# A change to a kernel

A Trainium2 kernel in raw Bass. Each change is traced through the code before it is run; then its result is given, and at the end why.

## The inputs

From the reference program:

~~~python
D_MODEL = 1024
BATCH = 1
SEQ = 512
DEPTH = 2
CTX_LEN = 256
GRID_W = 64
Q_BLOCK = 128
RET_CHUNK = 128
ROPE_BASE = 10000.0
NORM_EPS = 1e-6
N_MOD = 6
RET_HEADS = 4
RET_DK = 128
RET_DV = 256
RET_DECAY_START = 5.0
RET_BWD_OFFSET = 0.5
MLA_HEADS = 8
MLA_Q_RANK = 256
MLA_KV_RANK = 256
MLA_NOPE = 64
MLA_ROPE = 32
MLA_V = 128
GQA_HEADS = 8
GQA_KV_HEADS = 2
GQA_HD = 128
FFN_HIDDEN = ((8 * D_MODEL + 3 * 256 - 1) // (3 * 256)) * 256
RET_W = RET_HEADS * RET_DV
MLA_W = MLA_HEADS * MLA_V
GQA_W = GQA_HEADS * GQA_HD
N_BRANCH = 3
IN_SIZES = (
    RET_HEADS * RET_DK,
    RET_HEADS * RET_DK,
    RET_W,
    RET_W,
    MLA_Q_RANK,
    MLA_KV_RANK,
    MLA_ROPE,
    GQA_W,
    GQA_KV_HEADS * GQA_HD,
    GQA_KV_HEADS * GQA_HD,
    N_BRANCH * D_MODEL,
)
IN_DIM = sum(IN_SIZES)
kernel_name = 'hybrid_ret_mla_gqa_dit_trunk'
_drawn_inputs = setup_inputs
def setup_inputs(seed: int = 0) -> dict:
    key = jax.random.key(seed)
    ks = jax.random.split(key, 22)
    f32 = jnp.float32
    D = D_MODEL
    def normal(k, shape, s=1.0):
        return jax.random.normal(k, shape, f32) * s
    def dense(k, shape, fan_in, gain=1.0):
        return jax.random.normal(k, shape, f32) * (gain * fan_in ** -0.5)
    def norm_gain(k, shape):
        return 1.0 + 0.02 * jax.random.normal(k, shape, f32)
    return {
        'x': normal(ks[0], (BATCH, SEQ, D)),
        'c': normal(ks[1], (BATCH, D)),
        'ctx': normal(ks[2], (BATCH, CTX_LEN, D)),
        'c_ctx': normal(ks[3], (D,)),
        'w_mod': dense(ks[4], (DEPTH, D, N_MOD * D), D, 0.5),
        'b_mod': normal(ks[5], (DEPTH, N_MOD * D), 0.02),
        'g_mix': norm_gain(ks[6], (DEPTH, D)),
        'w_in': dense(ks[7], (DEPTH, D, IN_DIM), D),
        'g_mla_q': norm_gain(ks[8], (DEPTH, MLA_Q_RANK)),
        'g_mla_kv': norm_gain(ks[9], (DEPTH, MLA_KV_RANK)),
        'w_mla_qb': dense(ks[10], (DEPTH, MLA_Q_RANK, MLA_HEADS * (MLA_NOPE + MLA_ROPE)), MLA_Q_RANK),
        'w_mla_kvb': dense(ks[11], (DEPTH, MLA_KV_RANK, MLA_HEADS * (MLA_NOPE + MLA_V)), MLA_KV_RANK),
        'g_gqa_q': norm_gain(ks[12], (DEPTH, GQA_HD)),
        'g_gqa_k': norm_gain(ks[13], (DEPTH, GQA_HD)),
        'w_ret_o': dense(ks[14], (DEPTH, RET_W, D), RET_W),
        'w_mla_o': dense(ks[15], (DEPTH, MLA_W, D), MLA_W),
        'w_gqa_o': dense(ks[16], (DEPTH, GQA_W, D), GQA_W),
        'w_out': dense(ks[17], (DEPTH, D, D), D),
        'g_ffn': norm_gain(ks[18], (DEPTH, D)),
        'w_ffn_in': dense(ks[19], (DEPTH, D, 2 * FFN_HIDDEN), D),
        'w_ffn_out': dense(ks[20], (DEPTH, FFN_HIDDEN, D), FFN_HIDDEN),
        'g_final': norm_gain(ks[21], (D,)),
    }
def setup_inputs(seed=0):
    import zlib
    import numpy as np
    out = dict(_drawn_inputs(seed))
    spreads = {}
    factors = {'g_mix': 8.0,
     'g_mla_q': 8.0,
     'g_mla_kv': 8.0,
     'w_mla_qb': 2.944,
     'g_gqa_q': 8.0,
     'g_gqa_k': 8.0,
     'g_ffn': 6.684,
     'g_final': 2.743}
    for name, (base, spread) in spreads.items():
        noise = np.random.default_rng([zlib.crc32(name.encode()), seed]).standard_normal(out[name].shape)
        drawn = base * np.exp(spread * noise) if base else spread * noise
        out[name] = jnp.asarray(drawn.astype(out[name].dtype))
    for name, factor in factors.items():
        out[name] = (out[name] * factor).astype(out[name].dtype)
    return out
~~~

## The kernel

This version passes the check below. Parts that the changes do not touch are left out, as marked.

~~~python
from contextlib import ExitStack
import numpy as np
import concourse.bass as bass
from concourse import mybir
F32 = mybir.dt.float32
F32R = mybir.dt.float32r
ALU = mybir.AluOpType
ACT = mybir.ActivationFunctionType
AX = mybir.AxisListType
P = 128
D = 1024
LAT = 512
CTX = 256
TOK = LAT + CTX
DEPTH = 2
KT = D // P
# ... lines 17 to 19 left out
RET_HEADS, RET_DK, RET_DV = 4, 128, 256
MLA_HEADS, MLA_RANK, MLA_NOPE, MLA_ROPE, MLA_V = 8, 256, 64, 32, 128
MLA_QK = MLA_NOPE + MLA_ROPE
RKT = MLA_RANK // P
GQA_HEADS, GQA_KV, GQA_HD = 8, 2, 128
FFN = 2816
FT = FFN // P
GROUPS = [(0, 8), (8, 8), (16, 6)]
N_MOD = 6
EARLY = 2 * KT
CH = KT * P
O_RQ = 0
O_RK = O_RQ + RET_HEADS * RET_DK
# ... lines 33 to 35 left out
O_CKV = O_CQ + MLA_RANK
O_KR = O_CKV + MLA_RANK
O_GQ = O_KR + MLA_ROPE
O_GK = O_GQ + GQA_HEADS * GQA_HD
O_GV = O_GK + GQA_KV * GQA_HD
O_GATE = O_GV + GQA_KV * GQA_HD
G_LAYER = 2 * KT + 2 * RKT + 2
# ... lines 43 to 47 left out
def add(a, b, times=1):
# ... lines 49 to 51 left out
    return out
# ... lines 53 to 59 stand in the diff
    out = {name: nq for name in ("s_ready", "s_max", "s_nm", "s_exp")}
# ... lines 61 to 65 left out
    for part in parts:
# ... lines 67 to 70 left out
    def phase(kind, layer, turns, per, once=(), **args):
# ... lines 72 to 75 left out
    for layer in range(DEPTH):
        full = layer < DEPTH - 1
        nt = TOK if full else LAT
# ... lines 79 to 93 left out
        head = total({"chunk": 2, "free0": 3, "k_ready": 1}, PLAIN, PLAIN, ROPED)
# ... lines 95 to 138 left out
    def __init__(self, ph, i=0, end=False):
# ... lines 140 to 142 left out
    def v(self, name, k=0):
        per = self.per.get(name, 0)
        at = self.base.get(name, 0) + k
        return at + self.i * per if per else at
# ... lines 147 to 152 left out
        self.at, self.ka, self.nq, self.first = at, ka, nq, first
    def v(self, name, m):
        n = self.nq // 2 if name[0] == "y" else self.nq
        return self.at.v(name, self.ka * n + m + 1 + (0 if self.first else LAG.get(name, 0)))
# ... lines 157 to 166 left out
def build(nc, a):
    ctx = ExitStack()
    with ctx:
        def sb(name, shape, dt=F32):
            return ctx.enter_context(nc.sbuf_tensor(name, shape, dt))
        sems = {}
        def sem(name):
            if name not in sems:
                sems[name] = ctx.enter_context(nc.semaphore(name))
            return sems[name]
        at = (nc.sbuf_base + 31) // 32 * 32
# ... lines 178 to 180 left out
        at = (nc.sbuf_base + 31) // 32 * 32
# ... lines 182 to 186 left out
        kh, kl = sb("kh", [P, TOK], F32R), sb("kl", [P, TOK], F32R)
        qh, ql = sb("qh", [P, TOK], F32R), sb("ql", [P, TOK], F32R)
        q2h, q2l = sb("q2h", [P, TOK], F32R), sb("q2l", [P, TOK], F32R)
        vh, vl = sb("vh", [P, 2, TOK], F32R), sb("vl", [P, 2, TOK], F32R)
        tmp = sb("tmp", [P, 3, TOK])
        prob = sb("prob", [P, 4, TOK])
        pth, ptl = sb("pth", [P, 6, 2 * P], F32R), sb("ptl", [P, 6, 2 * P], F32R)
        rope = sb("rope", [P, 2, LAT])
        at = (nc.sbuf_base + 31) // 32 * 32
        fence = sb("fence", [P, DEC + 8])
        dec = nc.alloc_sbuf_tensor_at("dec", [P, DEC], F32, offset=at)
        k2h = nc.alloc_sbuf_tensor_at("k2h", [P, TOK], F32R, offset=at)
        k2l = nc.alloc_sbuf_tensor_at("k2l", [P, TOK], F32R, offset=at + 4 * TOK)
# ... lines 200 to 206 stand in the diff
        bmod = sb("bmod", [P, DEPTH, N_MOD * KT])
        cvec, csil = sb("cvec", [P, KT, 2]), sb("csil", [P, KT, 2])
# ... lines 209 to 214 left out
        ps = ctx.enter_context(nc.psum_tensor("ps", [P, 8 * LAT], F32))
        BANK = LAT
        def home(kind, i, k=0):
            def at(b):
# ... lines 219 to 221 left out
                return i + (n // 2 + GQA_HEADS // GQA_KV * (n % 2))
            return at
# ... lines 224 to 230 stand in the diff
        QSUM = TOK
        ROW = 5 * BANK
# ... lines 233 to 254 left out
        def _(act):
# ... lines 256 to 266 left out
                act.wait_ge(sem("v_stat"), at.v("v_stat", k + 1))
                act.activation(tmp[0:rows, 2, 0:nt], pair(AUX)[0:rows, 0:nt], ACT.Sqrt, bias=eps[0:rows, :],
                               scale=1.0 / n).then_inc(sem("v_std"), 1)
            def roped(at, kc, kv, kf, slot, dst, rows, r0, nt, scale=1.0, before=lambda: None):
                act.wait_ge(sem("product"), at.v("chunk", kc + 1))
                act.wait_ge(sem("v_lo"), at.v("v_lo", kv))
                act.activation(tmp[0:rows, 0, 0:nt], pair(slot)[0:rows, 0:nt], ACT.Copy,
                               scale=scale).then_inc(sem(f"free{slot}"), 1)
                before()
                act.wait_ge(sem("v_full"), at.v("v_full", kf + 1))
                act.activation(dst[r0:rows, 0:nt], tmp[r0:rows, 0, 0:nt], ACT.Copy).then_inc(sem("v_hi"), 1)
            def heads(ph):
                if ph["kind"].startswith("mla"):
                    return (lambda at, kp, par: mla_head(at, kp, par, ph["nt"])), lambda par: lambda n: MLA_QK ** -0.5
                return ((lambda at, kq, par: gqa_query(at, kq, par, ph["nt"], ph["layer"])),
                        lambda par: lambda n: qsc[:, par, n:n + 1])
# ... lines 283 to 307 left out
            def y_hi(c, b, home):
                col = 2 * P * (b % (c.nq // 2))
                act.wait_ge(sem("y_ready"), c.v("y_ready", b))
                act.activation(yh[:, bass.ds(home(b), 1), col:col + 2 * P], ps[:, OUTS:OUTS + 2 * P],
                               ACT.Copy).then_inc(sem("y_hi"), 1)
            def mla_head(at, kp, par, nt):
                def fill(n):
                    if n == 0:
# ... lines 316 to 326 stand in the diff
                            sem("e_hi"), 1)
                    if n == 3:
                        split(at, 2 * kp + 2)
                        plain(at, 2 * kp + 1, 0, vh[:, par, :])
                return fill
            def gqa_query(at, kq, par, nt, layer):
                col = layer * G_LAYER + 2 * KT + 2 * RKT
                def fill(n):
                    if n == 0:
                        split(at, kq + 1)
                    if n == 1:
                        act.wait_ge(sem("product"), at.v("chunk", kq + 1))
                        act.wait_ge(sem("v_lo"), at.v("v_lo", kq))
                        act.activation(tmp[:, 0, 0:nt], pair(0)[:, 0:nt], ACT.Copy, scale=gains[:, col:col + 1])
                        act.activation(tmp[:, 2, 0:nt], pair(0)[:, 0:nt], ACT.Square).then_inc(sem("free0"), 1)
                    if n == 3:
                        act.wait_ge(sem("v_stat"), at.v("v_stat", kq + 1))
                        act.activation(qsc[:, par, 0:nt // P], ps[:, QSUM:QSUM + nt // P], ACT.Sqrt,
                                       bias=eps[:, :], scale=1.0 / GQA_HD).then_inc(sem("v_std"), 1)
                        act.wait_ge(sem("v_full"), at.v("v_full", kq + 1))
                        act.activation(queries[par][0][:, 0:nt], tmp[:, 0, 0:nt], ACT.Copy).then_inc(
                            sem("v_hi"), 1)
                return fill
# ... lines 350 to 356 left out
            def root(at, n, nt):
                act.wait_ge(sem("sq_used"), at.v("sq_used", n))
                act.activation(tmp[:, 2, 0:nt], pair(AUX)[:, 0:nt], ACT.Sqrt, bias=eps[:, :],
                               scale=1.0 / D).then_inc(sem("n_std"), 1)
# ... lines 361 to 364 left out
                               ACT.Square).then_inc(sem("o_sq"), 1)
# ... lines 366 to 377 stand in the diff
                kind, layer, at, end = ph["kind"], ph["layer"], At(ph), At(ph, end=True)
# ... lines 379 to 406 left out
                elif kind == "mla_in":
                    if layer:
                        act.wait_ge(sem("x_out"), 16 * KT)
                    act.dma_start(rope[:, :, :], a["rope"][1]).then_inc(sem("tab_in"), 16)
                    for j, (nt_j, which) in enumerate(((TOK if layer < DEPTH - 1 else LAT, 0), (TOK, 1))):
# ... lines 412 to 415 left out
                                act.wait_ge(sem("v_lo"), at.v("v_lo", 2))
# ... lines 417 to 422 left out
                        for k in range(RKT):
                            act.wait_ge(sem("v_norm"), at.v("v_norm", 2 * j + k + 1))
                            act.activation(ranks[:, which, 0, k, 0:nt_j], tmp[:, k, 0:nt_j],
# ... lines 426 to 433 stand in the diff
                    fill = head(at, 0, 0)
# ... lines 435 to 446 left out
                    act.wait_ge(sem("free1"), at.v("free1"))
                    act.dma_start(rope[:, :, :], a["rope"][0]).then_inc(sem("tab_in"), 16)
# ... lines 449 to 451 left out
                        act.wait_ge(sem("v_lo"), at.v("v_lo", j))
                        act.activation(tmp[:, 0, :], pair(0)[:, :], ACT.Copy)
                        act.activation(tmp[:, 1, :], pair(0)[:, :], ACT.Square).then_inc(sem("free0"), 1)
                        split(at, 2 * j + 2)
                        act.wait_ge(sem("product"), at.v("chunk", 2 * j + 2))
                        act.activation(prob[:, 0, :], pair(1)[:, :], ACT.Copy).then_inc(sem("free1"), 1)
# ... lines 458 to 460 left out
                        act.wait_ge(sem("v_full"), at.v("v_full", j + 1))
                        act.activation(keys[j][0][:, :], tmp[:, 0, :], ACT.Copy).then_inc(sem("v_hi"), 1)
# ... lines 463 to 470 left out
                            act.wait_ge(sem("v_lo"), at.v("v_lo"))
                            act.wait_ge(sem("y_lo"), at.v("y_lo"))
                            act.wait_ge(sem("product"), t.v("chunk", c + 1))
                            act.wait_ge(sem("free1"), t.v("free1", k - 1))
                            act.activation(tmp[:, k, 0:nt], pair(0)[:, 0:nt],
                                           ACT.Sigmoid).then_inc(sem("free0"), 1)
# ... lines 477 to 480 left out
                    act.wait_ge(sem("free1"), at.v("free1"))
# ... lines 482 to 486 left out
                        act.wait_ge(sem("v_lo"), t.v("v_lo"))
# ... lines 488 to 494 left out
                        act.activation(tmp[:, 0, 0:nt], pair(0)[:, 0:nt], ACT.Copy).then_inc(sem("free0"), 1)
# ... lines 496 to 498 left out
                        act.wait_ge(sem("v_full"), t.v("v_full", 1))
                        act.activation(qh[:, 0:nt], tmp[:, 0, 0:nt], ACT.Copy).then_inc(sem("v_hi"), 1)
# ... lines 501 to 504 left out
                                act.wait_ge(sem("v_lo"), t.v("v_lo", 2))
# ... lines 506 to 523 left out
                        act.wait_ge(sem("v_stat"), t.v("v_stat", 1))
# ... lines 525 to 527 left out
                            act.wait_ge(sem("v_full"), t.v("v_full", 3 + e))
                            act.activation(yh[:, bass.ds(2 * i + e, 1), 0:nt], prob[:, e, 0:nt],
                                           ACT.Copy).then_inc(sem("v_hi"), 1)
# ... lines 531 to 569 left out
                            act.wait_ge(sem("free1"), t.v("free1", k - 1))
                            act.activation(tmp[:, k, 0:nt], pair(0)[:, 0:nt], ACT.Silu).then_inc(sem("free0"), 1)
                            split(t, 2 * k + 2)
                            act.wait_ge(sem("free1"), t.v("free1", k + 1))
# ... lines 574 to 581 left out
        def _(dve):
# ... lines 583 to 587 left out
            def plain(at, ke, slot, hi, lo, rows=P, nt=TOK):
                dve.wait_ge(sem("e_hi"), at.v("e_hi", ke + 1))
                dve.tensor_tensor(lo[0:rows, 0:nt], pair(slot)[0:rows, 0:nt], hi[0:rows, 0:nt].bitcast(F32),
                                  ALU.subtract).then_inc(sem(f"free{slot}"), 1)
            def rstd(at, k, nt):
# ... lines 593 to 612 stand in the diff
                for n in range(c.steps(last)):
                    if n < c.nq:
# ... lines 615 to 617 left out
                        dve.tensor_reduce(mx[:, n:n + 1], ps[:, s0:s0 + w], AX.X, ALU.max).then_inc(
# ... lines 619 to 641 left out
            def y_lo(c, b, home):
                dve.wait_ge(sem("y_hi"), c.v("y_hi", b))
                col = 2 * P * (b % (c.nq // 2))
                cols = slice(col, col + 2 * P)
# ... lines 646 to 667 stand in the diff
                    if n == 0:
# ... lines 669 to 678 stand in the diff
                        plain(at, 2 * kp + 1, 0, vh[:, par, :], vl[:, par, :])
                return fill
            def gqa_query(at, kq, par, nt):
                nq = nt // P
                def fill(n):
                    if n == 0:
# ... lines 685 to 693 stand in the diff
                        dve.wait_ge(sem("v_rstd"), at.v("v_rstd", kq + 1))
# ... lines 695 to 701 stand in the diff
                    return (lambda at, kp, par: mla_head(at, kp, par, ph["nt"])), lambda par: lambda n: MLA_QK ** -0.5
                return ((lambda at, kq, par: gqa_query(at, kq, par, ph["nt"])),
                        lambda par: lambda n: qsc[:, par, n:n + 1])
            def mod_add(at, km, layer, j):
                dve.wait_ge(sem("m_fold"), at.v("m_fold", km + 1))
                dve.tensor_tensor(mods[:, layer, bass.ds(j, 1), :], ps[:, FOLD[km % 2]:FOLD[km % 2] + 2].unsqueeze(1),
                                  bmod[:, layer, bass.ds(j, 1)].unsqueeze(2).to_broadcast([P, 1, 2]),
# ... lines 709 to 715 stand in the diff
            for ph in PHASES:
# ... lines 717 to 755 left out
                elif kind == "mla_in":
                    for j, nt_j in enumerate((TOK if layer < DEPTH - 1 else LAT, TOK)):
# ... lines 758 to 764 left out
                                                     op0=ALU.mult, op1=ALU.mult).then_inc(sem("v_norm"), 1)
                        for k in range(RKT):
                            dve.wait_ge(sem("v_norm"), at.v("v_norm", 2 * j + k + 1))
                            dve.wait_ge(sem("v_hi"), at.v("v_hi", 2 * j + k + 1))
                            dve.tensor_tensor(ranks[:, j, 1, k, 0:nt_j], tmp[:, k, 0:nt_j],
                                              ranks[:, j, 0, k, 0:nt_j].bitcast(F32), ALU.subtract).then_inc(
                                sem("v_lo"), 1)
                    split(at, 5)
# ... lines 773 to 780 stand in the diff
                elif kind in ("mla_first", "gqa_first"):
                    head, scale = heads(ph)
                    fill = head(at, 0, 0)
# ... lines 784 to 794 left out
                elif kind == "gqa_in":
                    tabs += 1
                    dve.wait_ge(sem("tab_in"), 16 * tabs)
                    for j in range(GQA_KV):
# ... lines 799 to 801 left out
                        col = g0 + 2 * KT + 2 * RKT + 1
                        dve.scalar_tensor_tensor(out=tmp[:, 0, :], in0=tmp[:, 0, :], scalar=gains[:, col:col + 1],
                                                 in1=tmp[:, 2, :], op0=ALU.mult, op1=ALU.mult).then_inc(
                            sem("v_norm"), 1)
                        dve.wait_ge(sem("vt_hi"), at.v("vt_hi", j + 1))
# ... lines 807 to 813 stand in the diff
                        for k in range(2):
# ... lines 815 to 817 left out
                            dve.wait_ge(sem("free0"), t.v("free0", k + 1))
                            dve.wait_ge(sem("product"), t.v("chunk", c + 2))
                            z = xz[:, bass.ds(2 * i + k, 1), 0:nt]
                            dve.tensor_tensor(z if ph["first"] else prob[:, k:k + 1, 0:nt],
                                              pair(1)[:, 0:nt].unsqueeze(1), tmp[:, k:k + 1, 0:nt],
                                              ALU.mult).then_inc(sem("free1"), 1)
                            if not ph["first"]:
                                dve.wait_ge(sem("free1"), t.v("free1", k + 1))
# ... lines 826 to 829 left out
                elif kind == "ret":
                    split(at, 1)
                    def turn(i, last=False):
# ... lines 833 to 836 left out
# ... lines 837 to 845 stand in the diff
                        for u in range(units):
                            w = LAT if u < 6 else CTX
# ... lines 848 to 866 left out
                                              ALU.mult).then_inc(sem("v_full"), 1)
                        for e in range(2):
                            dve.wait_ge(sem("v_full"), t.v("v_full", 3 + e))
                            dve.wait_ge(sem("v_hi"), t.v("v_hi", 3 + e))
                            dve.tensor_tensor(yl[:, bass.ds(2 * i + e, 1), 0:nt], prob[:, e:e + 1, 0:nt],
                                              yh[:, bass.ds(2 * i + e, 1), 0:nt].bitcast(F32),
                                              ALU.subtract).then_inc(sem("v_lo"), 1)
# ... lines 874 to 919 left out
                            dve.wait_ge(sem("free0"), t.v("free0", k + 1))
# ... lines 921 to 923 left out
                                              ALU.mult).then_inc(sem("free1"), 1)
# ... lines 925 to 932 left out
            def attend(at, ka, nt, first=False, last=False):
                c = Tiles(at, ka, nt // P, first)
                for n in range(c.nq + last):
                    m = n - 1
                    if c.has(m):
                        w = TOK if m % c.nq < 4 else CTX
                        col = m % c.nq
                        pool.wait_ge(sem("s_rinv"), c.v("s_rinv", m))
                        pool.tensor_tensor(prob[:, c.prob(m), 0:w], prob[:, c.prob(m), 0:w],
                                           ri[:, col:col + 1].to_broadcast([P, w]), ALU.mult).then_inc(
                            sem("s_pn"), 1)
# ... lines 944 to 995 left out
        def _(pe):
            def three(outs, lhs, rhs, start, stop):
                for n, (w, x) in enumerate(((0, 0), (0, 1), (1, 0))):
                    for out, cols in outs:
                        ins = pe.matmul(out, lhs[w], rhs[x](cols), start=start and n == 0, stop=stop and n == 2)
                return ins
            def project(at, kc, slot, kfree, mov, kts, nt, cut, rows=P, kt0=0, ktn=None, done=True, piece=False, late={}):
                s = at.slot(kc)
                if kfree is not None and (at.base.get(f"free{slot}", 0) + kfree > 0 or not isinstance(at.i, int)):
                    pe.wait_ge(sem(f"free{slot}"), at.v(f"free{slot}", kfree))
                pe.wait_ge(sem("w_lo"), at.v("chunk", kc + 1))
                for kt in range(kts):
                    g = kt0 + kt
                    if g in late:
                        pe.wait_ge(sem(late[g][0]), late[g][1])
                    outs = [(pair(slot)[0:rows, r0:r1], (r0, r1)) for r0, r1 in ranges(nt)]
                    ins = three(outs, [w[:, s, cut(kt if piece else g)] for w in (wh, wl)],
                                [lambda c, x=x: x(g, c) for x in mov], g == 0, g == (ktn or kts) - 1)
                if done:
                    ins.then_inc(sem("product"), 1)
                return ins
# ... lines 1017 to 1022 left out
            def stats(at, src, slots, nt, k):
                for n, x in enumerate(slots):
                    for r0, r1 in ranges(nt):
# ... lines 1026 to 1035 stand in the diff
                        if c.has(n - 2):
                            pe.wait_ge(sem("s_exp"), c.v("s_exp", n - 2))
# ... lines 1038 to 1045 stand in the diff
                            values(c, n - 3, par if n >= 3 else 1 - par)
# ... lines 1047 to 1080 left out
            def mla_head(at, kp, nt):
                c0 = 2 * kp
# ... lines 1083 to 1095 stand in the diff
                                        [w[:, s, kt * 256:kt * 256 + MLA_NOPE] for w in (wh, wl)],
                                        [lambda c, x=x: x(kt, c) for x in R[1]], kt == 0, kt == RKT - 1)
                        ins.then_inc(sem("k_ready"), 1)
                    if n == 3:
                        pe.wait_ge(sem("free0"), at.v("free0", 3 * kp + 2))
                        for tt in range(TOK // P):
                            for kt in range(RKT):
                                ins = three([(pair(0)[:, tt * P:(tt + 1) * P], None)],
                                            [x(kt, (tt * P, (tt + 1) * P)) for x in R[1]],
                                            [lambda c, w=w: w[:, s, kt * 256 + 64:kt * 256 + 192] for w in (wh, wl)],
                                            kt == 0, kt == RKT - 1)
                        ins.then_inc(sem("product"), 1)
                return fill
            def gqa_query(at, kq, nt):
                def fill(n):
                    if n < 2:
                        project(at, kq, 0, kq if n == 0 else None, H, KT // 2, nt, whole, kt0=n * KT // 2,
                                ktn=KT, done=n == 1)
                    if n == 2:
                        pe.wait_ge(sem("free0"), at.v("free0", kq + 1))
                        for j in range(nt // P):
# ... lines 1117 to 1132 stand in the diff
                nt, turns = ph.get("nt"), ph["turns"]
# ... lines 1134 to 1159 left out
                elif kind == "mla_in":
                    for j, nt_j in enumerate((TOK if layer < DEPTH - 1 else LAT, TOK)):
                        for k in range(RKT):
                            project(at, 2 * j + k, k, j, H, KT, nt_j, whole, late=normed(at))
# ... lines 1164 to 1200 stand in the diff
                        stats(at, tmp, (1,), TOK, j)
                        pe.wait_ge(sem("free1"), at.v("free1", j + 1))
                        for tt in range(TOK // P):
# ... lines 1204 to 1211 stand in the diff
                        for k in range(2):
# ... lines 1213 to 1215 left out
                            pe.wait_ge(sem("v_lo"), at.v("v_lo"))
# ... lines 1217 to 1220 left out
                elif kind == "ret":
                    units = 8 if nt > LAT else 6
                    with pe.Fori(0, turns) as i:
# ... lines 1224 to 1228 left out
                        pe.wait_ge(sem("v_lo"), t.v("v_lo"))
                        pe.wait_ge(sem("free1"), t.v("free1", 1))
                        for tt in range(TOK // P):
                            for e in range(2):
                                c0 = 5 * BANK + (2 * tt + e) * P
# ... lines 1234 to 1245 stand in the diff
                            pe.wait_ge(sem(f"free{e}"), t.v(f"free{e}", 3))
# ... lines 1247 to 1275 left out
                        ins.then_inc(sem("v_stat"), 1)
# ... lines 1277 to 1296 left out
                elif kind == "ffn":
                    with pe.Fori(0, turns) as i:
                        t = At(ph, i)
# ... lines 1300 to 1305 stand in the diff
    tok = np.arange(LAT)
    c, s = np.ones((P, LAT)), np.zeros((P, LAT))
# ... lines 1308 to 1324 stand in the diff
    for h in range(RET_HEADS):
# ... lines 1326 to 1331 left out
def stream_of(w):
    out = np.zeros((NCHUNK, P, CH), np.float32)
    n = 0
    def put(m, at=0, step=P):
        nonlocal n
# ... lines 1337 to 1353 stand in the diff
                put(col(O_GATE + branch * D, m))
# ... lines 1355 to 1371 stand in the diff
        for m in range(KT):
            put(w["w_out"][layer][:, m * P:(m + 1) * P])
        for g, (t0, tiles) in enumerate(GROUPS):
# ... lines 1375 to 1381 left out
def kernel(**inputs):
    import concourse.bacc as bacc
    from concourse.bass_utils import run_bass_kernel_spmd as run
# ... lines 1385 to 1391 stand in the diff
        "cvec": np.ascontiguousarray(np.stack([tiles(w["c"][0]), tiles(w["c_ctx"])], 2)),
        "bmod": np.ascontiguousarray(np.stack([tiles(b) for b in w["b_mod"]], 1)),
# ... lines 1394 to 1400 stand in the diff
            0, 3, 2, 1, 4).reshape(DEPTH * N_MOD * KT, P, CH)),
# ... lines 1402 to 1409 left out
~~~

## The check

Each version is built for the chip and then run in the instruction-level simulator with its race detector on. The run must end, and the outputs must be finite and agree with the reference within bounds. A version can fail by a data race, a semaphore race, a deadlock, NaN or inf, wrong values, a read of memory that it has not written, or a refusal by the build. The simulator fills memory that was never written with NaN and refuses most reads of bytes that still belong to an earlier tile. The race detector takes semaphore waits and drains, with what follows from them, as order. Queue order serves between TensorE's matmuls and transposes, except in the row-tile case below; on another engine it does not order a compute instruction's write after an earlier compute instruction's read, whatever the distance. It also counts as data races, when nothing orders them, two engines on one PSUM bank and 32-partition quadrant, reads included; two matmuls from different row tiles of one tiling mode into one bank and quadrant; and two Pool instructions in which different Q7 cores both read or both write the same 16 partitions, the cores being counted from each operand's start partition. A wait on an engine's compute instruction covers its earlier compute instructions. Most reads of SBUF or PSUM bytes last written under another tensor's name are refused, padding included.

## Change 1, to the kernel above

~~~diff
--- before.py
+++ after.py
@@ -53,7 +53,7 @@
 PLAIN = {"e_hi": 1}
 VECTOR = {"m_in": 1, "m_prod": 1, "m_row": 1, "m_fold": 1, "m_add": 1}
 VALUES = {"vt": 1, "vt_hi": 1, "vt_lo": 1}
-ROPED = {"v_perm": 1, "v_c": 1, "v_s": 1, "v_full": 1, "v_hi": 1, "v_lo": 1}
+ROPED = {"v_c": 1, "v_s": 2, "v_full": 1, "v_hi": 1, "v_lo": 1}
 NORMED = {"v_stat": 1, "v_std": 1, "v_rstd": 1, "v_norm": 1}
 LAG = {"s_rinv": 1, "s_pn": 1, "t_ready": 2, "t_hi": 2, "t_lo": 2, "y_ready": 2, "y_hi": 2, "y_lo": 2}
 def attention(nq, first=0, last=0):
@@ -200,7 +200,6 @@
         mraw = nc.alloc_sbuf_tensor_at("mraw", [P, CH], F32, offset=at)
         keys, queries = ((kh, kl), (k2h, k2l)), ((qh, ql), (q2h, q2l))
         prob_f = prob[:, :, :].rearrange("p a b -> p (a b)")
-        perm = sb("perm", [P, 2, P])
         ident, ones = sb("ident", [P, P]), sb("ones", [P, P])
         eps = sb("eps", [P, 1])
         gains = sb("gains", [P, NGAIN])
@@ -224,7 +223,6 @@
         def pair(slot):
             return ps[:, 2 * BANK * slot:2 * BANK * slot + TOK]
         AUX = 2
-        TURN = 0
         TRANS = 2 * BANK
         OUTS = TRANS + TOK
         SCORES = (4 * BANK, 6 * BANK)
@@ -316,11 +314,11 @@
                         split(at, 2 * kp + 1)
                         act.wait_ge(sem("product"), at.v("chunk", 2 * kp + 1))
                         act.wait_ge(sem("v_lo"), at.v("v_lo", kp))
-                        act.activation(tmp[0:MLA_QK, 0, 0:nt], pair(0)[0:MLA_QK, 0:nt], ACT.Copy).then_inc(
+                        act.activation(tmp[:, 0, 0:nt], pair(0)[:, 0:nt], ACT.Copy).then_inc(
                             sem("free0"), 1)
                     if n == 2:
                         act.wait_ge(sem("v_full"), at.v("v_full", kp + 1))
-                        act.activation(queries[par][0][0:MLA_QK, 0:nt], tmp[0:MLA_QK, 0, 0:nt],
+                        act.activation(queries[par][0][:, 0:nt], tmp[:, 0, 0:nt],
                                        ACT.Copy).then_inc(sem("v_hi"), 1)
                         act.wait_ge(sem("k_ready"), at.v("k_ready", kp + 1))
                         act.activation(keys[par][0][0:MLA_NOPE, :], pair(0)[0:MLA_NOPE, :], ACT.Copy).then_inc(
@@ -366,12 +364,12 @@
             def load_x(src, t):
                 act.dma_start(xz[:, t, :], src[t * P:(t + 1) * P, :]).then_inc(sem("x_in"), 16)
             act.dma_start(cvec[:, :, :], a["cvec"]).then_inc(sem("c_in"), 16)
-            for dst, name in ((gains[:, :], "gains"), (bmod[:, :, :], "bmod"), (perm[:, :, :], "perm"),
+            for dst, name in ((gains[:, :], "gains"), (bmod[:, :, :], "bmod"),
                               (ident[:, :], "ident")):
                 act.dma_start(dst, a[name]).then_inc(sem("const_in"), 16)
             act.wait_ge(sem("c_in"), 16)
             act.activation(csil[:, :, :], cvec[:, :, :], ACT.Silu).then_inc(sem("c_silu"), 1)
-            act.wait_ge(sem("const_in"), 64)
+            act.wait_ge(sem("const_in"), 48)
             act.wait_ge(sem("eps_set"), 1)
             split(At(PHASES[0]), 0)
             for ph in PHASES:
@@ -426,8 +424,8 @@
                                            ACT.Copy).then_inc(sem("v_hi"), 1)
                     split(at, 5)
                     split(at, 6)
-                    roped(at, 5, 4, 0, 0, kh, MLA_QK, MLA_NOPE, TOK)
-                    act.activation(k2h[MLA_NOPE:MLA_QK, :], tmp[MLA_NOPE:MLA_QK, 0, :], ACT.Copy).then_inc(
+                    roped(at, 5, 4, 0, 0, kh, P, MLA_NOPE, TOK)
+                    act.activation(k2h[MLA_NOPE:P, :], tmp[MLA_NOPE:P, 0, :], ACT.Copy).then_inc(
                         sem("v_hi"), 1)
                 elif kind in ("mla_first", "gqa_first"):
                     head, scale = heads(ph)
@@ -593,20 +591,13 @@
                 dve.wait_ge(sem("v_std"), at.v("v_std", k + 1))
                 dve.reciprocal(tmp[:, 2, 0:nt], tmp[:, 2, 0:nt]).then_inc(sem("v_rstd"), 1)
                 dve.wait_ge(sem("v_rstd"), at.v("v_rstd", k + 1))
-            def roped(at, kv, kp, slot, kfree, hi, lo, rows, r0, nt, bank=6 * BANK):
+            def roped(at, kv, kp, slot, kfree, hi, lo, r0, nt):
                 dve.wait_ge(sem(f"free{slot}"), at.v(f"free{slot}", kfree))
-                dve.tensor_tensor(tmp[0:rows, 1, 0:LAT], tmp[0:rows, 0, 0:LAT], rope[0:rows, 0, :],
-                                  ALU.mult).then_inc(sem("v_c"), 1)
-                dve.wait_ge(sem("v_perm"), at.v("v_perm", kp + 1))
-                dve.tensor_tensor(tmp[0:rows, 2, 0:LAT], ps[0:rows, bank:bank + LAT], rope[0:rows, 1, :],
-                                  ALU.mult).then_inc(sem("v_s"), 1)
-                dve.wait_ge(sem("v_c"), at.v("v_c", kp + 1))
-                dve.wait_ge(sem("v_s"), at.v("v_s", kp + 1))
-                dve.tensor_tensor(tmp[0:rows, 0, 0:LAT], tmp[0:rows, 1, 0:LAT], tmp[0:rows, 2, 0:LAT],
-                                  ALU.add).then_inc(sem("v_full"), 1)
+                cosine(at, r0)
+                sine(at, kp, r0)
                 dve.wait_ge(sem("v_full"), at.v("v_full", kv[1] + 1))
                 dve.wait_ge(sem("v_hi"), at.v("v_hi", kv[0] + 1))
-                dve.tensor_tensor(lo[r0:rows, 0:nt], tmp[r0:rows, 0, 0:nt], hi[r0:rows, 0:nt].bitcast(F32),
+                dve.tensor_tensor(lo[r0:P, 0:nt], tmp[r0:P, 0, 0:nt], hi[r0:P, 0:nt].bitcast(F32),
                                   ALU.subtract).then_inc(sem("v_lo"), 1)
             def attend(at, ka, nt, scale, home, fill=lambda n: None, first=False, last=False):
                 c = Tiles(at, ka, nt // P, first)
@@ -646,22 +637,23 @@
                 dve.tensor_tensor(yl[:, bass.ds(home(b), 1), cols], ps[:, OUTS:OUTS + 2 * P].unsqueeze(1),
                                   yh[:, bass.ds(home(b), 1), cols].bitcast(F32),
                                   ALU.subtract).then_inc(sem("y_lo"), 1)
-            def cosine(at, kv, rows):
-                dve.tensor_tensor(tmp[0:rows, 1, 0:LAT], tmp[0:rows, 0, 0:LAT], rope[0:rows, 0, :],
+            def cosine(at, r0):
+                dve.tensor_tensor(tmp[r0:P, 1, 0:LAT], tmp[r0:P, 0, 0:LAT], rope[r0:P, 0, :],
                                   ALU.mult).then_inc(sem("v_c"), 1)
-            def sine(at, kv, rows):
-                dve.wait_ge(sem("v_perm"), at.v("v_perm", kv + 1))
-                dve.tensor_tensor(tmp[0:rows, 2, 0:LAT], ps[0:rows, TURN:TURN + LAT], rope[0:rows, 1, :],
-                                  ALU.mult).then_inc(sem("v_s"), 1)
-                dve.wait_ge(sem("v_c"), at.v("v_c", kv + 1))
-                dve.wait_ge(sem("v_s"), at.v("v_s", kv + 1))
-                dve.tensor_tensor(tmp[0:rows, 0, 0:LAT], tmp[0:rows, 1, 0:LAT], tmp[0:rows, 2, 0:LAT],
+            def sine(at, kp, r0):
+                mid = (r0 + P) // 2
+                for src, dst in ((slice(r0, mid), slice(mid, P)), (slice(mid, P), slice(r0, mid))):
+                    dve.tensor_tensor(tmp[dst, 2, 0:LAT], tmp[src, 0, 0:LAT], rope[src, 1, :],
+                                      ALU.mult).then_inc(sem("v_s"), 1)
+                dve.wait_ge(sem("v_c"), at.v("v_c", kp + 1))
+                dve.wait_ge(sem("v_s"), at.v("v_s", 2 * kp + 2))
+                dve.tensor_tensor(tmp[r0:P, 0, 0:LAT], tmp[r0:P, 1, 0:LAT], tmp[r0:P, 2, 0:LAT],
                                   ALU.add).then_inc(sem("v_full"), 1)
-            def query_lo(at, kv, par, rows, nt):
+            def query_lo(at, kv, par, nt):
                 dve.wait_ge(sem("v_full"), at.v("v_full", kv + 1))
                 dve.wait_ge(sem("v_hi"), at.v("v_hi", kv + 1))
-                dve.tensor_tensor(queries[par][1][0:rows, 0:nt], tmp[0:rows, 0, 0:nt],
-                                  queries[par][0][0:rows, 0:nt].bitcast(F32), ALU.subtract).then_inc(
+                dve.tensor_tensor(queries[par][1][:, 0:nt], tmp[:, 0, 0:nt],
+                                  queries[par][0][:, 0:nt].bitcast(F32), ALU.subtract).then_inc(
                     sem("v_lo"), 1)
             def mla_head(at, kp, par, nt):
                 def fill(n):
@@ -669,10 +661,10 @@
                         split(at, 2 * kp + 1)
                     if n == 1:
                         dve.wait_ge(sem("free0"), at.v("free0", 3 * kp + 1))
-                        cosine(at, kp, MLA_QK)
-                        sine(at, kp, MLA_QK)
+                        cosine(at, MLA_NOPE)
+                        sine(at, kp, MLA_NOPE)
                     if n == 2:
-                        query_lo(at, kp, par, MLA_QK, nt)
+                        query_lo(at, kp, par, nt)
                         plain(at, 2 * kp, 0, *keys[par], rows=MLA_NOPE)
                     if n == 3:
                         split(at, 2 * kp + 2)
@@ -685,9 +677,9 @@
                         split(at, kq + 1)
                     if n == 1:
                         dve.wait_ge(sem("free0"), at.v("free0", kq + 1))
-                        cosine(at, kq, P)
+                        cosine(at, 0)
                     if n == 2:
-                        sine(at, kq, P)
+                        sine(at, kq, 0)
                     if n == 3:
                         dve.wait_ge(sem("v_std"), at.v("v_std", kq + 1))
                         dve.reciprocal(qsc[:, par, 0:nq], qsc[:, par, 0:nq]).then_inc(sem("v_rstd"), 1)
@@ -695,7 +687,7 @@
                         dve.tensor_scalar(qsc[:, par, 0:nq], qsc[:, par, 0:nq], GQA_HD ** -0.5, None,
                                           ALU.mult).then_inc(sem("v_norm"), 1)
                         dve.wait_ge(sem("v_norm"), at.v("v_norm", kq + 1))
-                        query_lo(at, kq, par, P, nt)
+                        query_lo(at, kq, par, nt)
                 return fill
             def heads(ph):
                 if ph["kind"].startswith("mla"):
@@ -709,7 +701,7 @@
                                   ALU.add).then_inc(sem("m_add"), 1)
             dve.memset(ones[:, :], 1.0).then_inc(sem("ones_set"), 1)
             dve.memset(eps[:, :], EPS).then_inc(sem("eps_set"), 1)
-            dve.wait_ge(sem("const_in"), 64)
+            dve.wait_ge(sem("const_in"), 48)
             split(At(PHASES[0]), 0)
             x_loads = 1
             tabs = 0
@@ -773,8 +765,8 @@
                     split(at, 6)
                     tabs += 1
                     dve.wait_ge(sem("tab_in"), 16 * tabs)
-                    roped(at, (4, 0), 0, 0, 3, kh, kl, MLA_QK, MLA_NOPE, TOK)
-                    rows = slice(MLA_NOPE, MLA_QK)
+                    roped(at, (4, 0), 0, 0, 3, kh, kl, MLA_NOPE, TOK)
+                    rows = slice(MLA_NOPE, P)
                     dve.wait_ge(sem("v_hi"), at.v("v_hi", 6))
                     dve.tensor_tensor(k2l[rows, :], tmp[rows, 0, :], k2h[rows, :].bitcast(F32),
                                       ALU.subtract).then_inc(sem("v_lo"), 1)
@@ -807,7 +799,7 @@
                         dve.tensor_tensor(vl[:, j, :], pair(1)[:, :], vh[:, j, :].bitcast(F32),
                                           ALU.subtract).then_inc(sem("vt_lo"), 1)
                         dve.wait_ge(sem("v_norm"), at.v("v_norm", j + 1))
-                        roped(at, (j, j), j, 0, j + 1, *keys[j], P, 0, TOK)
+                        roped(at, (j, j), j, 0, j + 1, *keys[j], 0, TOK)
                 elif kind == "merge":
                     with dve.Fori(0, turns) as i:
                         t = At(ph, i)
@@ -837,9 +829,9 @@
                         dve.tensor_tensor(vl_f[:, :], ps[:, 5 * BANK:8 * BANK], vh_f[:, :].bitcast(F32),
                                           ALU.subtract).then_inc(sem("vt_lo"), 1)
                         split(t, 4)
-                        roped(t, (0, 0), 0, 0, 2, qh, ql, P, 0, nt, 4 * BANK)
+                        roped(t, (0, 0), 0, 0, 2, qh, ql, 0, nt)
                         split(t, 5)
-                        roped(t, (1, 1), 1, 1, 2, kh, kl, P, 0, TOK, 4 * BANK)
+                        roped(t, (1, 1), 1, 1, 2, kh, kl, 0, TOK)
                         split(t, 6)
                         units = 8 if nt > LAT else 6
                         dve.wait_ge(sem("dec_in"), t.v("dec", 1) * 16)
@@ -1026,10 +1018,7 @@
                         ins = pe.matmul(pair(AUX)[:, r0:r1], ones[:, :], src[:, x, r0:r1], start=n == 0,
                                         stop=n == len(slots) - 1)
                 ins.then_inc(sem("v_stat"), 1)
-            def rotate(which, rows, bank=6 * BANK):
-                pe.matmul(ps[0:rows, bank:bank + LAT], perm[0:rows, which, 0:rows], tmp[0:rows, 0, 0:LAT],
-                          start=True, stop=True).then_inc(sem("v_perm"), 1)
-            def attend(at, ka, par, nt, rows, fill=lambda n: None, first=False, last=False):
+            def attend(at, ka, par, nt, fill=lambda n: None, first=False, last=False):
                 c = Tiles(at, ka, nt // P, first)
                 for n in range(c.steps(last)):
                     if n < c.nq:
@@ -1038,8 +1027,8 @@
                         s0 = SCORES[n % 2]
                         spans = [(s0, (0, LAT)), (s0 + LAT, (LAT, TOK))] if n < 4 else [(s0, (LAT, TOK))]
                         outs = [(ps[:, o:o + x[1] - x[0]], x) for o, x in spans]
-                        three(outs, [q[0:rows, n * P:(n + 1) * P] for q in queries[par]],
-                              [lambda x, k=k: k[0:rows, x[0]:x[1]] for k in keys[par]], True, True).then_inc(
+                        three(outs, [q[:, n * P:(n + 1) * P] for q in queries[par]],
+                              [lambda x, k=k: k[:, x[0]:x[1]] for k in keys[par]], True, True).then_inc(
                             sem("s_ready"), 1)
                     if n % 2 == 0:
                         if c.has(n - 3):
@@ -1083,13 +1072,9 @@
                 def fill(n):
                     s = at.slot(c0 + 1)
                     if n == 0:
-                        project(at, c0, 0, 3 * kp, R[0], RKT, nt,
-                                lambda kt: slice(kt * P, kt * P + MLA_QK), rows=MLA_QK)
-                    if n == 1:
+                        project(at, c0, 0, 3 * kp, R[0], RKT, nt, whole)
+                    if n == 2:
                         pe.wait_ge(sem("free0"), at.v("free0", 3 * kp + 1))
-                        rotate(1, MLA_QK, TURN)
-                    if n == 2:
-                        pe.wait_ge(sem("v_s"), at.v("v_s", kp + 1))
                         pe.wait_ge(sem("w_lo"), at.v("chunk", c0 + 2))
                         for kt in range(RKT):
                             ins = three([(pair(0)[0:MLA_NOPE, r0:r1], (r0, r1)) for r0, r1 in ranges(TOK)],
@@ -1117,16 +1102,13 @@
                             ins = pe.matmul(ps[:, QSUM + j:QSUM + j + 1], tmp[:, 2, j * P:(j + 1) * P],
                                             ones[:, 0:1], start=True, stop=True)
                         ins.then_inc(sem("v_stat"), 1)
-                        rotate(0, P, TURN)
-                    if n == 3:
-                        pe.wait_ge(sem("v_s"), at.v("v_s", kq + 1))
                 return fill
             def heads(ph):
                 if ph["kind"].startswith("mla"):
-                    return (lambda at, kp: mla_head(at, kp, ph["nt"])), MLA_QK
-                return (lambda at, kq: gqa_query(at, kq, ph["nt"])), P
+                    return lambda at, kp: mla_head(at, kp, ph["nt"])
+                return lambda at, kq: gqa_query(at, kq, ph["nt"])
             pe.wait_ge(sem("c_silu"), 1)
-            pe.wait_ge(sem("const_in"), 64)
+            pe.wait_ge(sem("const_in"), 48)
             pe.wait_ge(sem("ones_set"), 1)
             for ph in PHASES:
                 kind, layer, at = ph["kind"], ph["layer"], At(ph)
@@ -1164,37 +1146,32 @@
                         for k in range(RKT):
                             pe.wait_ge(sem(f"free{k}"), at.v(f"free{k}", j + 1))
                         stats(at, prob, (0, 1), nt_j, j)
-                    cut = lambda kt: slice(kt * P, kt * P + MLA_QK)
-                    project(at, 4, 0, 2, H, KT // 2, TOK, cut, rows=MLA_QK, ktn=KT, piece=True)
-                    project(at, 5, 0, None, H, KT // 2, TOK, cut, rows=MLA_QK, kt0=KT // 2, ktn=KT, piece=True)
-                    pe.wait_ge(sem("free0"), at.v("free0", 3))
-                    rotate(1, MLA_QK)
+                    project(at, 4, 0, 2, H, KT // 2, TOK, whole, ktn=KT, piece=True)
+                    project(at, 5, 0, None, H, KT // 2, TOK, whole, kt0=KT // 2, ktn=KT, piece=True)
                 elif kind in ("mla_first", "gqa_first"):
-                    head, rows = heads(ph)
+                    head = heads(ph)
                     pe.wait_ge(sem("v_lo"), at.v("v_lo"))
                     fill = head(at, 0)
                     for n in range(4):
                         fill(n)
                     pe.wait_ge(sem("v_lo"), at.v("v_lo", 1))
-                    attend(at, 0, 0, nt, rows, head(at, 1), first=True)
+                    attend(at, 0, 0, nt, head(at, 1), first=True)
                 elif kind in ("mla", "gqa"):
-                    head, rows = heads(ph)
+                    head = heads(ph)
                     with pe.Fori(0, turns) as i:
                         t = At(ph, i)
                         for k in range(2):
                             pe.wait_ge(sem("v_lo"), t.v("v_lo", k))
-                            attend(t, k, 1 - k, nt, rows, head(t, k))
+                            attend(t, k, 1 - k, nt, head(t, k))
                 elif kind in ("mla_last", "gqa_last"):
                     pe.wait_ge(sem("v_lo"), at.v("v_lo"))
                     pe.wait_ge(sem("free0"), at.v("free0"))
-                    attend(at, 0, 1, nt, heads(ph)[1], last=True)
+                    attend(at, 0, 1, nt, last=True)
                 elif kind == "gqa_in":
                     pe.wait_ge(sem("m_add"), at.v("m_add"))
                     for j in range(GQA_KV):
                         project(at, 2 * j, 0, j, H, KT, TOK, whole)
                         if j:
-                            pe.wait_ge(sem("v_norm"), at.v("v_norm", j))
-                            rotate(0, P)
                             pe.wait_ge(sem("vt_lo"), at.v("vt_lo", j))
                         project(at, 2 * j + 1, 1, j, H, KT, TOK, whole)
                         pe.wait_ge(sem("free0"), at.v("free0", j + 1))
@@ -1204,8 +1181,6 @@
                             ins = pe.transpose(pair(1)[:, tt * P:(tt + 1) * P], prob[:, 0, tt * P:(tt + 1) * P],
                                                ident[:, :])
                         ins.then_inc(sem("vt"), 1)
-                    pe.wait_ge(sem("v_norm"), at.v("v_norm", GQA_KV))
-                    rotate(0, P)
                 elif kind == "merge":
                     with pe.Fori(0, turns) as i:
                         t = At(ph, i)
@@ -1234,12 +1209,7 @@
                                 ins = pe.transpose(ps[:, c0:c0 + P], prob[:, e, tt * P:(tt + 1) * P], ident[:, :])
                         ins.then_inc(sem("vt"), 1)
                         project(t, 3, 1, 1, H, KT, TOK, whole)
-                        pe.wait_ge(sem("free0"), t.v("free0", 2))
-                        rotate(0, P, 4 * BANK)
                         project(t, 4, 0, 2, H, KT, nt, whole)
-                        pe.wait_ge(sem("free1"), t.v("free1", 2))
-                        pe.wait_ge(sem("v_s"), t.v("v_s", 1))
-                        rotate(0, P, 4 * BANK)
                         project(t, 5, 1, 2, H, KT, nt, whole)
                         pe.wait_ge(sem("v_lo"), t.v("v_lo", 2))
                         for e in range(2):
@@ -1300,6 +1270,9 @@
                         for k in range(2):
                             for j in range(2):
                                 project(t, 2 * k + j, j, k, H, KT, nt, whole, late=normed(at))
+def halves(dim):
+    q = dim // 4
+    return [np.r_[h * q:(h + 1) * q, (2 + h) * q:(3 + h) * q] for h in range(2)]
 def rope_table(dim, lead):
     half = dim // 4
     inv = (ROPE_BASE ** (-np.arange(half) / half)).astype(np.float32)
@@ -1308,17 +1281,10 @@
     for part, pos in enumerate((tok // GRID_W, tok % GRID_W)):
         ang = (inv[:, None] * pos[None, :].astype(np.float32)).astype(np.float64)
         for h in range(2):
-            rows = slice(lead + (2 * part + h) * half, lead + (2 * part + h + 1) * half)
-            c[rows], s[rows] = np.cos(ang), np.sin(ang)
+            r0 = lead + h * (P - lead) // 2 + part * half
+            c[r0:r0 + half] = np.cos(ang)
+            s[r0:r0 + half] = np.sin(ang) * (1 - 2 * h)
     return np.stack([c, s], 1).astype(np.float32)
-def perm_table(dim, lead):
-    half = dim // 4
-    m = np.zeros((P, P), np.float32)
-    for part in range(2):
-        for r in range(half):
-            lo, hi = lead + 2 * part * half + r, lead + (2 * part + 1) * half + r
-            m[hi, lo], m[lo, hi] = -1.0, 1.0
-    return m
 def decay_table():
     out = np.zeros((RET_HEADS, P, DEC), np.float64)
     p = np.arange(P)[:, None]
@@ -1337,17 +1303,25 @@
         kt, cols = m.shape[0] // P, m.shape[1]
         out[n].reshape(P, CH // step, step)[:, :kt, at:at + cols] = m.reshape(kt, P, cols).transpose(1, 0, 2)
         n += 1
+    def split_rope(m, lead):
+        wide = np.zeros((m.shape[0], P), np.float32)
+        wide[:, :lead] = m[:, :lead]
+        for h, cols in enumerate(halves(m.shape[1] - lead)):
+            r0 = lead + h * (P - lead) // 2
+            wide[:, r0:r0 + len(cols)] = m[:, lead + cols]
+        return wide
     for layer in range(DEPTH):
         win = w["w_in"][layer]
         col = lambda o, k=0, c=P: win[:, o + k * P:o + k * P + c]
         for o in (O_CQ, O_CKV):
             for k in range(RKT):
                 put(col(o, k))
+        kr = split_rope(np.pad(col(O_KR, 0, MLA_ROPE), ((0, 0), (MLA_NOPE, 0))), MLA_NOPE)
         for k in range(2):
-            put(col(O_KR, 0, MLA_ROPE)[k * D // 2:(k + 1) * D // 2], at=MLA_NOPE)
+            put(kr[k * D // 2:(k + 1) * D // 2])
         for h in range(MLA_HEADS):
             step = MLA_NOPE + MLA_V
-            put(w["w_mla_qb"][layer][:, h * MLA_QK:(h + 1) * MLA_QK])
+            put(split_rope(w["w_mla_qb"][layer][:, h * MLA_QK:(h + 1) * MLA_QK], MLA_NOPE))
             put(w["w_mla_kvb"][layer][:, h * step:(h + 1) * step], step=256)
         def merge(branch, name):
             for m in range(KT):
@@ -1355,17 +1329,17 @@
                 put(w[name][layer][:, m * P:(m + 1) * P])
         merge(1, "w_mla_o")
         for kv in range(GQA_KV):
-            put(col(O_GK, kv))
+            put(split_rope(col(O_GK, kv), 0))
             put(col(O_GV, kv))
         for h in range(GQA_HEADS // GQA_KV):
             for kv in range(GQA_KV):
-                put(col(O_GQ, kv * (GQA_HEADS // GQA_KV) + h))
+                put(split_rope(col(O_GQ, kv * (GQA_HEADS // GQA_KV) + h), 0))
         merge(2, "w_gqa_o")
         for h in range(RET_HEADS):
             for e in range(2):
                 put(col(O_RV, 2 * h + e))
-            put(col(O_RQ, h))
-            put(col(O_RK, h))
+            put(split_rope(col(O_RQ, h), 0))
+            put(split_rope(col(O_RK, h), 0))
             for e in range(2):
                 put(col(O_RG, 2 * h + e))
         merge(0, "w_ret_o")
@@ -1385,7 +1359,8 @@
     w = {name: np.asarray(x) for name, x in inputs.items()}
     def tiles(v):
         return v.reshape(-1, P).T
-    gains = [tiles(w[name][layer]) for layer in range(DEPTH)
+    order = {name: np.concatenate(halves(GQA_HD)) for name in ("g_gqa_q", "g_gqa_k")}
+    gains = [tiles(w[name][layer][order[name]] if name in order else w[name][layer]) for layer in range(DEPTH)
              for name in ("g_mix", "g_ffn", "g_mla_q", "g_mla_kv", "g_gqa_q", "g_gqa_k")] + [tiles(w["g_final"])]
     arrays = {
         "xT": np.ascontiguousarray(np.concatenate([w["x"][0], w["ctx"][0]], 0).T),
@@ -1394,7 +1369,6 @@
         "gains": np.ascontiguousarray(np.concatenate(gains, 1)),
         "stream": stream_of(w),
         "rope": np.stack([rope_table(RET_DK, 0), rope_table(MLA_ROPE, MLA_NOPE)]),
-        "perm": np.ascontiguousarray(np.stack([perm_table(RET_DK, 0), perm_table(MLA_ROPE, MLA_NOPE)], 1)),
         "ident": np.eye(P, dtype=np.float32),
         "dec": decay_table(),
         "wmod": np.ascontiguousarray(w["w_mod"].reshape(DEPTH, KT, P, N_MOD * KT, P).transpose(
~~~

### Trace

1. The hunks, in order:
 - `ROPED` drops `v_perm` and gives `v_s` two counts.
 - Buffer `perm` and the constant `TURN` go.
 - ACT `mla_head` copies 128 rows of `tmp[:, 0]` and of the queries instead of 96.
 - The `perm` load goes, and `const_in` waits fall from 64 to 48 on ACT, DVE and PE.
 - MLA key rope covers rows 64:128 of `kh`, `k2h`, `kl`, `k2l`.
 - DVE `roped`, `cosine` and `sine` now build the rotated half by two partition-shifted multiplies into `tmp[dst, 2]`, with no `v_perm` wait. `query_lo` takes 128 rows.
 - DVE callers follow.
 - PE loses `rotate` and the waits beside it (`v_s` in both heads, `free0` in `mla_in`, `v_norm` in `gqa_in`, `free0`/`free1`/`v_s` in `ret`). `attend` contracts 128 rows.
 - Host: `halves`, a new `rope_table`, `split_rope`, gain reordering, no `perm` array.

2. Constants. Three DMAs remain (`gains`, `bmod`, `ident`), each `then_inc(sem("const_in"), 16)`, so 48. All three waiters say 48. Closed.

3. Rotation arithmetic. For dim 128, q = 32, `halves` gives [0:32, 64:96] and [32:64, 96:128]. The old pairs were lo = 2·part·half + r and hi = (2·part+1)·half + r, so partners are now 64 rows apart. The table puts part p of half h at `h*64 + p*32`, with sine sign +1 for h = 0 and -1 for h = 1. The upper result takes `tmp[lo] * (+sin)` and the lower takes `tmp[hi] * (-sin)`, which matches the old matrix (`m[hi, lo] = -1`, `m[lo, hi] = 1` with output m.T @ x). For MLA, lead 64 and dim 32: q = 8, halves of 16 columns go to rows 64:80 and 96:112, and table rows are 64+8p and 96+8p. The same layout. Gains `g_gqa_q` and `g_gqa_k` are permuted alike. Retention q and k are permuted alike, so their dot products are unchanged.

4. Padding rows. Are rows 80:96 and 112:128 written? `wide` starts as zeros, `whole` projects 128 columns, and the ACT copy writes `tmp[:, 0]`. With table sine 0 there, `tmp[dst, 2]` becomes 0 and the sum 0. Keys: rows 0:64 come from the `e_hi` copy, 64:128 from `roped` and the `k2h` copy over `tmp[MLA_NOPE:P, 0, :]`. Low parts cover the same rows. Every row that the 128-row scores read has a writer, under the right name. The two key chunks each hold 4 k-tiles of 128 columns, which fits `piece=True` with `whole`.

5. Operand legality in `sine`. With r0 = 0: inputs start at 0 or 64 and output at 64 or 0. With r0 = 64: mid = 96, starts 64 and 96, 32 rows each. Both SBUF inputs, `tmp[src, 0]` and `rope[src, 1]`, start in one quadrant, so the Trainium skill's hang condition in "VectorE: DVE Perf Modes" for inputs starting in different quadrants is not met. The shifted output is its own operand with its own start partition.

6. Counts. Two `v_s` increments per rope against `2 * kp + 2`: kp = 0 waits for base+2, kp = 1 for base+4, and `ROPED` carries 2 per rope into the bases. The add overwrites `tmp[r0:P, 0]`, which the two sine multiplies and the cosine read. The `v_c` and `v_s` waits precede it. Closed.

7. The removed PE waits in `mla_head`. At n == 2 PE overwrites `pair(0)` with the key part. The former wait on `v_s` protected DVE's read of the turned product in bank 0, and no such read remains. The ACT read of the query is covered by `free0` at `3 * kp + 1`, now at n == 2. DVE's writes to `tmp[:, 2]` there have as earlier reader only the previous add, waited on through `v_full` in `query_lo`, for the first head in `roped`. Closed.

8. What did `v_perm` also order? In `gqa_query`, ACT at n == 1 writes `tmp[:, 0]` and then `tmp[:, 2, 0:nt]` with `ACT.Square`, incrementing `free0`. PE at n == 2:
 `pe.wait_ge(sem("free0"), at.v("free0", kq + 1))`, then matmuls reading `tmp[:, 2, j * P:(j + 1) * P]`, the last incrementing `v_stat`. The old code issued `rotate(0, P, TURN)` after them, and its `v_perm` increment therefore covered those reads. DVE's old `sine` waited on `v_perm` before writing `tmp[:, 2]`.

9. The new DVE stream for kq = 0 in `gqa_first`: fill(0) splits weights. fill(1) waits `free0` at 1 and runs `cosine(at, 0)`, reading slot 0 and writing slot 1. fill(2) runs `sine(at, kq, 0)`, whose first instruction writes `tmp[64:128, 2, 0:512]` with no wait at all in front. Its `v_c` and `v_s` waits come after both writes. The only wait on the statistics is in fill(3), `v_std` at `kq + 1`, too late.

10. Could another line order it? PE and DVE are both released by the same `free0` count. PE then issues nt/P matmuls (6 for layer 0, 4 for layer 1) over columns 0 to nt; DVE writes columns 0 to 511. Columns j = 0..3 overlap. In `gqa_first` the first head runs without attention between the fills, and PE's stage 2 increments only `v_stat`, which DVE does not wait on before `sine`. The write after read is unordered. If DVE is first, the sums of squares also turn into sums of rotated values.

11. In the turning phases the fills sit inside `attend`; DVE waits on scores there, but the visible `s_ready` increment for step 2 precedes PE's fill work, so it does not cover those matmuls. Some attention lines are left out; `gqa_first` does not need them.

12. Remaining ropes. `gqa_in`: PE statistics read `tmp` slot 1; the `v_std`, `v_rstd`, `v_norm` chain precedes `roped`, whose writes to slots 1 and 2 are thus ordered after PE and after DVE's normalising read. `ret`: the first `roped` ends in a wait on `v_full` before the second writes slots 1 and 2. Both close. In `mla_in`, the norm work waits on `v_norm` before `split(at, 5)`. Also ordered.

13. `QSUM` = 768 lies in bank 1. ACT's read there is ordered before the next projection through `v_std`, `query_lo` and PE's `v_lo` wait at the next turn, so dropping the n == 3 wait does no harm.

14. Weighing: the layout, the tables, the padding and the counts hold. The dropped `v_perm` wait leaves DVE's write of `tmp[:, 2]` in `gqa_query` unordered against PE's statistics reads, on every schedule and from layer 0's `gqa_first`. Wrong values could follow from it, but the detector should report the race first. The forecast is a data race.

Verdict before the run: it fails with a data race (chance of passing: 4 in 100).

### Result

The version failed with a data race.

~~~text
RaceCondition: Single-core race (core 0)
READ(tmp) without proper synchronization with prior op WRITE(tmp) which is DVE instruction #395, but this READ is only synchronized with DVE instructions through #392.
Prior Instruction I-4103 : DVE TensorTensor out=[dt.float32@tmp_set+148992:[[2304, 64], [1, 512]]] in=[dt.float32@tmp_set:[[2304, 64], [1, 512]], dt.float32@rope_set+512:[[1024, 64], [1, 512]]] op=AluOpType.mult  update:S[v_s]++1
Current Instruction I-10029 :  PE Matmult wait:S[free0]>=38 out=[dt.float32@ps_set+768:[[4096, 128], [1, 1]]] in=[dt.float32@ones_set:[[128, 128], [1, 1]], dt.float32@tmp_set+1536:[[2304, 128], [1, 128]]] start_tensor_calc=True stop_tensor_calc=True tile_size=(128, 128) tile_position=(0, 0) 
~~~

## Trying a fix

Steps 8 to 10 found it: DVE #395 is `sine`'s first write (64 rows from partition 64, column 1536, slot 2), and the PE Matmult into `ps` 768 reads that slot after only `free0` >= 38. DVE needs `v_stat` at `kq + 1` before `sine`.

~~~diff
--- before.py
+++ after.py
@@ -680,4 +680,5 @@
                         cosine(at, 0)
                     if n == 2:
+                        dve.wait_ge(sem("v_stat"), at.v("v_stat", kq + 1))
                         sine(at, kq, 0)
                     if n == 3:
~~~

The last statistics matmul raises `v_stat`, and a wait on it covers PE's earlier reads of slot 2, so both shifted writes follow them. PE raises it in the same fill that used to raise `v_perm`, and needs only `free0` from ACT's fill(1), so no new cycle should arise. ACT already uses the same count. The remaining risk is a second fault in a removed wait or in the new row layout. Chance of passing: 87 in 100.

The patched version passed the check.

The run confirms that the wait on `v_stat` removes the reported race and uncovers no second fault; the patched version was not run on a chip. The patch cures the fault and keeps the rotation on DVE. It gives up the overlap of `sine` with the statistics matmuls, including, where `nt` is 768, those of columns 512 to 767, which `sine` does not write. The printed lines show no other place that needs the same wait.

## Why change 1 failed

The rule comes from the check's text: only waits and drains, with what follows from them, order a write on DVE after a read on PE. Before the change, `rotate(0, P, TURN)` followed the statistics matmuls and `sine` waited for its `v_perm`; a wait on a PE compute instruction covers the earlier ones, so it also kept the squares until they were read.

On a chip. The hazard is real there too (not run): the Trainium skill's "Trainium Architecture — The Big Picture" calls unsynchronised access to one memory a real hazard, and a late PE would sum rotated products instead of squares.

The trace in hindsight. The forecast was right. Steps 8 to 10 decided it. The message reports the read as the later access, the order that step 10 also allowed with "If DVE is first". Step 11 rests on left-out lines, since the printed part of PE's `attend` does not show where `fill` is called; the added wait stands in `gqa_query`'s fill and so serves those phases as well. The patched version, which differs from the failing one by that one wait, passed, so the check found no fault in what steps 2 to 7, 12 and 13 closed: the table, the padding, the counts and the other removed waits.

To carry over. When a change removes a cross-engine operation and the wait on its semaphore, list every earlier instruction of the producing engine that the wait also covered, and check what the waiting engine reads and writes next against what those instructions read and wrote. Where two accesses conflict and nothing else orders them, putting a wait back restores the order.
